# A change to a kernel

A Trainium2 kernel in Tile. Each change is traced through the code before it is run; then its result is given, and at the end why.

## The inputs

From the reference program:

~~~python
D_MODEL = 1024
BATCH = 1
SEQ = 256
DEPTH = 2
D_MIX = D_MODEL
N_ATTN_HEADS = 8
HEAD_DIM = 64
D_ATTN = N_ATTN_HEADS * HEAD_DIM
D_LRU = D_MIX - D_ATTN
N_LRU_BLOCKS = 8
LRU_BLOCK = D_LRU // N_LRU_BLOCKS
CONV_WIDTH = 4
LRU_C = 8.0
DILATED_PATTERNS = ((128, 1), (512, 4), (2048, 16))
N_BUCKETS = 32
MAX_DISTANCE = 2048
D_IN = 3 * D_ATTN + 2 * D_LRU
D_FF_DENSE = 2816
N_EXPERTS = 8
TOP_K = 2
D_FF_EXPERT = 3584
N_DENSE = (DEPTH + 1) // 2
N_MOE = DEPTH // 2
DEEPNORM_ALPHA = (2.0 * DEPTH) ** 0.25
DEEPNORM_BETA = (8.0 * DEPTH) ** -0.25
LN_EPS = 1e-5
RMS_EPS = 1e-6
NEG_INF = -1e30
kernel_name = 'hybrid_rglru_dilated_attn_moe'
f32 = jnp.float32
_drawn_inputs = setup_inputs
def setup_inputs(seed: int = 0) -> dict:
    key = jax.random.key(seed)
    ks = jax.random.split(key, 24)
    nrm = lambda k, shape, scale: jax.random.normal(k, shape, f32) * scale
    a0 = jax.random.uniform(ks[9], (DEPTH, D_LRU), f32, minval=0.9, maxval=0.999)
    s0 = a0 ** (1.0 / LRU_C)
    return {
        'x': nrm(ks[0], (BATCH, SEQ, D_MODEL), 1.0),
        'w_in': nrm(ks[1], (DEPTH, D_MODEL, D_IN), D_MODEL ** -0.5),
        'conv_w': nrm(ks[2], (DEPTH, CONV_WIDTH, 1, D_LRU), CONV_WIDTH ** -0.5),
        'conv_b': nrm(ks[3], (DEPTH, D_LRU), 0.01),
        'w_a': nrm(ks[4], (DEPTH, N_LRU_BLOCKS, LRU_BLOCK, LRU_BLOCK), LRU_BLOCK ** -0.5),
        'b_a': nrm(ks[5], (DEPTH, D_LRU), 0.01),
        'w_x': nrm(ks[6], (DEPTH, N_LRU_BLOCKS, LRU_BLOCK, LRU_BLOCK), LRU_BLOCK ** -0.5),
        'b_x': nrm(ks[7], (DEPTH, D_LRU), 0.01),
        'lru_lambda': jnp.log(s0) - jnp.log1p(-s0),
        'rel_bias': nrm(ks[8], (N_BUCKETS, N_ATTN_HEADS), 0.5),
        'g_attn': 1.0 + nrm(ks[10], (DEPTH, D_ATTN), 0.02),
        'g_lru': 1.0 + nrm(ks[11], (DEPTH, D_LRU), 0.02),
        'w_out': nrm(ks[12], (DEPTH, D_MIX, D_MODEL), D_MIX ** -0.5 * DEEPNORM_BETA),
        'ln1_g': 1.0 + nrm(ks[13], (DEPTH, D_MODEL), 0.02),
        'ln1_b': nrm(ks[14], (DEPTH, D_MODEL), 0.01),
        'ln2_g': 1.0 + nrm(ks[15], (DEPTH, D_MODEL), 0.02),
        'ln2_b': nrm(ks[16], (DEPTH, D_MODEL), 0.01),
        'ffn_w_gate': nrm(ks[17], (N_DENSE, D_MODEL, D_FF_DENSE), D_MODEL ** -0.5),
        'ffn_w_up': nrm(ks[18], (N_DENSE, D_MODEL, D_FF_DENSE), D_MODEL ** -0.5),
        'ffn_w_down': nrm(ks[19], (N_DENSE, D_FF_DENSE, D_MODEL), D_FF_DENSE ** -0.5 * DEEPNORM_BETA),
        'router_w': nrm(ks[20], (N_MOE, D_MODEL, N_EXPERTS), D_MODEL ** -0.5),
        'moe_w_gate': nrm(ks[21], (N_MOE, N_EXPERTS, D_MODEL, D_FF_EXPERT), D_MODEL ** -0.5),
        'moe_w_up': nrm(ks[22], (N_MOE, N_EXPERTS, D_MODEL, D_FF_EXPERT), D_MODEL ** -0.5),
        'moe_w_down': nrm(ks[23], (N_MOE, N_EXPERTS, D_FF_EXPERT, D_MODEL), D_FF_EXPERT ** -0.5 * DEEPNORM_BETA),
    }
def setup_inputs(seed=0):
    import zlib
    import numpy as np
    out = dict(_drawn_inputs(seed))
    spreads = {}
    factors = {'b_a': 22.949, 'b_x': 8.0, 'g_attn': 6.386, 'g_lru': 11.953}
    for name, (base, spread) in spreads.items():
        noise = np.random.default_rng([zlib.crc32(name.encode()), seed]).standard_normal(out[name].shape)
        drawn = base * np.exp(spread * noise) if base else spread * noise
        out[name] = __import__('jax').numpy.asarray(drawn.astype(out[name].dtype))
    for name, factor in factors.items():
        out[name] = (out[name] * factor).astype(out[name].dtype)
    return out
~~~

## The kernel

This version passes the check below. Parts that the changes do not touch are left out, as marked.

~~~python
import math
from contextlib import ExitStack
import concourse.bass as bass
import concourse.tile as tile
from concourse import mybir
from concourse.bass import ds
from concourse._compat import with_exitstack
F32 = mybir.dt.float32
F32R = mybir.dt.float32r
I32 = mybir.dt.int32
AF = mybir.ActivationFunctionType
ALU = mybir.AluOpType
AX = mybir.AxisListType
P = 128
D = 1024
S = 256
H = 8
DA = 512
DIN = 2560
FD = 2816
FE = 3584
E = 8
DEPTH = 2
ALPHA = (2.0 * DEPTH) ** 0.25
LN_EPS = 1e-5
RMS_EPS = 1e-6
GELU_C = math.sqrt(2.0 / math.pi)
KC = D // P
UNSEL = 1024.0
NHI = 4
SLOT = {"wb": 0, "uc": 1, "qT": 2, "kT": 3, "rg": 4, "ig": 5, "av": 6, "th": 7, "gt": 8, "tg": 9,
# ... lines 32 to 37 stand in the diff
class WeightStream:
    def __init__(self, tc, pool, units):
        self.nc = tc.nc
        self.units = units
        self.loaded = 0
        self.n_hi = 0
        self.n_lo = 0
        self.taken = 0
# ... lines 46 to 71 stand in the diff
    def _split_tile(self, i, kind):
        slot = self.ring[kind].pop(0)
        self.ring[kind].append(slot)
        return self._tile(slot, i, kind, F32R)
    def _fill(self):
        while self.free and self.loaded < len(self.units):
# ... lines 78 to 84 stand in the diff
        self.loaded += 1
        if i == 0:
            for j, (a, _) in enumerate(self._parts(i)):
                self.nc.sync.dma_start(w[a], src[a])
# ... lines 89 to 101 stand in the diff
            m = 4 if i == 0 else 2
            return [((slice(None), slice(j * k // m, (j + 1) * k // m)), None) for j in range(m)]
        return [((slice(None),), None)]
    def _hi(self):
        i = self.n_hi
        while self.loaded <= i:
            self._load()
        w = self.w[i]
        hi = self._split_tile(i, "hi")
        for a, sc in self._parts(i):
            if sc is None:
                self.nc.scalar.activation(hi[a], w[a], AF.Copy)
            else:
                self.nc.scalar.activation(hi[a], w[a], AF.Copy, scale=sc)
            if i == 0:
                self.first[1](0)
        self.hl[i] = [hi]
        self.n_hi += 1
    def _lo(self, engine=None):
        i = self.n_lo
# ... lines 122 to 134 stand in the diff
                V.scalar_tensor_tensor(lo[a], w[a], sc, hi[a].bitcast(F32),
                                       op0=ALU.mult, op1=ALU.subtract)
            if i == 0:
# ... lines 138 to 155 stand in the diff
        while self.n_lo <= i:
            self._lo()
        self.taken += 1
        self.ahead(look)
        return self.hl.pop(i)
@with_exitstack
def trunk(ctx, tc, x, xT, w_in, w_out, prm, wbd, rb, ohc, cst, ln1_g, ln1_b, ln2_g, ln2_b,
          ffn_w_gate, ffn_w_up, ffn_w_down, router_w, moe_w_gate, moe_w_up, moe_w_down, out):
    nc = tc.nc
    V, A, T, G = nc.vector, nc.scalar, nc.tensor, nc.gpsimd
    base = ctx.enter_context(tc.tile_pool(name="base", bufs=1))
    ps = ctx.enter_context(tc.tile_pool(name="ps", bufs=1, space=bass.MemoryType.PSUM))
    dram = ctx.enter_context(tc.tile_pool(name="dram", bufs=1, space=bass.MemoryType.DRAM))
    ctx.enter_context(tc.manual_schedule())
    cnt = [0]
    def sm(shape=None):
        cnt[0] += 1
        t = ps.tile([P, 512], F32, name=f"sm{cnt[0]}", tag="sm", bufs=4)
        if shape:
            t = t.rearrange("p (a b) -> p a b", a=shape)
        return t
    bank_pool = [None, None]
    def banks():
        if bank_pool[0] is not None:
            bank_pool[0].close()
        cnt[0] += 1
        bank_pool[0] = ExitStack()
        bank_pool[1] = bank_pool[0].enter_context(
            tc.tile_pool(name=f"banks{cnt[0]}", bufs=1, space=bass.MemoryType.PSUM, reuse_waits="tile"))
    def halves():
        cnt[0] += 1
        return [bank_pool[1].tile([P, 512], F32, name=f"acc{cnt[0]}_{i}", tag="acc", bufs=4) for i in range(2)]
    def big(shape=None):
        cnt[0] += 1
        t = bank_pool[1].tile([P, 1024], F32, name=f"big{cnt[0]}", tag="big", bufs=2)
        if shape:
            t = t.rearrange("p (a b) -> p a b", a=shape)
        return t
    def mm(o, l, r, first, last):
        T.matmul(o, l, r, start=first, stop=last)
    units = []
    TS = [slice(0, P), slice(P, S)]
    HS = [slice(0, 512), slice(512, 1024)]
    def prm_col(L, i, c):
        j = L * 72 + i * 4 + c
        return prms[:, j:j + 1]
    def ln_col(L, which, gb, k):
# ... lines 203 to 209 stand in the diff
        for i, c in enumerate((4, 6, 0, 2)):
# ... lines 211 to 216 stand in the diff
            unit(ffn_w_gate[fp], 8)
            unit(ffn_w_up[fp], 8)
            if fp > 0:
# ... lines 220 to 236 stand in the diff
    mx_stack = ExitStack()
    lnq = mx_stack.enter_context(tc.tile_pool(name="lnq", bufs=1))
    mpool = mx_stack.enter_context(tc.tile_pool(name="mpool", bufs=1))
    prms = lnq.tile([P, 144], F32, name="prms")
    all_units()
    U = WeightStream(tc, wpool, units)
    mxp = ctx.enter_context(tc.tile_pool(name="mxp", bufs=1, side="right"))
    xh = mxp.tile([P, KC, S], F32R, name="xh", tag="xh")
    xl = mxp.tile([P, KC, S], F32R, name="xl", tag="xl")
    ax = mxp.tile([P, 2, D], F32, name="ax", tag="ax")
    csts = base.tile([P, 384], F32, name="csts")
    ident = csts[:, 0:128]
    iota = csts[:, 128:256]
    jmask = csts[:, 256:384].rearrange("p (t a b) -> p t a b", t=2, a=8)
    setup = mpool.tile([P, 1024], F32, name="setup", tag=f"m4_{SLOT['setup']}")
# ... lines 252 to 261 left out
    V.tensor_scalar(onesr, ones[:, 0:1].to_broadcast([P, P]), 1.0, None, op0=ALU.mult)
    bias_t = mxp.tile([P, H, S], F32, name="bias_t", tag="bias_t")
    rw = lnq.tile([P, KC, E], F32, name="rw")
    def row_bcast(v):
        return bass.AP(tensor=v.tensor, offset=v.offset, ap=[[0, P], [1, D]])
    def ln_params(g, b, L):
        tg = lnq.tile([P, D], F32, name=f"lng{cnt[0]}", tag="lng")
        tb = lnq.tile([P, D], F32, name=f"lnb{cnt[0]}", tag="lnb")
        cnt[0] += 1
        nc.sync.dma_start(tg, row_bcast(g[L]))
        nc.sync.dma_start(tb, row_bcast(b[L]))
        return tg, tb
    def rsqrt(o, ms, eps, scale):
        V.tensor_scalar(o, ms, scale, eps, op0=ALU.mult, op1=ALU.add)
        G.tensor_tensor(out=o, in0=o, in1=mhalf, op=ALU.pow)
    class LayerNorm:
        def __init__(self, r, gb, o):
            self.r, self.gb, self.o = r, gb, o
            self.st = lnp.tile([P, 2, 6], F32, name=f"st{cnt[0]}", tag="st", bufs=2)
            self.mv = lnp.tile([P, 2], F32, name=f"mv{cnt[0]}", tag="mv", bufs=2)
            cnt[0] += 1
        def stats(self, hf):
            V.bn_stats(self.st[:, hf, :], self.r[:, HS[hf]])
# ... lines 285 to 300 left out
    def run(mms, between={}):
# ... lines 302 to 305 left out
    xt = [rt.tile([P, D], F32, name=f"xt{t}") for t in range(2)]
# ... lines 307 to 331 left out
        for _ in range(n):
# ... lines 333 to 341 left out
    U.first = (x_load, x_split)
    U.after = {2: bias_loads, 3: small_loads}
# ... lines 344 to 351 left out
        G.tensor_scalar(zv, lam, 1.0, 0.0, op0=ALU.mult, op1=ALU.max)
        G.tensor_tensor(out=ev, in0=ev, in1=zv, op=ALU.add)
        A.activation(ev, ev, AF.Exp, scale=-1.0)
        G.tensor_scalar(zv, ev, 2.0, None, op0=ALU.add)
        V.reciprocal(z2, zv)
        G.tensor_tensor(out=zv, in0=ev, in1=z2, op=ALU.mult)
        G.tensor_tensor(out=z2, in0=zv, in1=zv, op=ALU.mult)
# ... lines 359 to 362 left out
        G.tensor_tensor(out=sr, in0=sr, in1=zv, op=ALU.mult)
        G.tensor_scalar(ev, lam, -1.0, 0.0, op0=ALU.mult, op1=ALU.max)
        G.tensor_scalar(sr, sr, 2.0, None, op0=ALU.mult)
        G.tensor_tensor(out=sr, in0=sr, in1=ev, op=ALU.add)
# ... lines 367 to 375 left out
        G.tensor_tensor(out=rwg, in0=rw, in1=col(0), op=ALU.mult)
        G.tensor_tensor(out=rwt, in0=rw, in1=col(1), op=ALU.mult)
    def router_bias():
        V.tensor_reduce(out=rwb, in_=rwt.rearrange("p k e -> p e k"), op=ALU.add, axis=AX.X)
# ... lines 380 to 395 left out
    def proj_unit(p, w, o):
        wh, wl = w
        for c in range(2):
            cs = slice(c * P, (c + 1) * P)
# ... lines 400 to 410 left out
    def first_projects(prev):
# ... lines 412 to 414 left out
        for t in range(2):
            p = sm(2)
            mms = []
            for j in range(2):
                wh, wl = w[j]
# ... lines 420 to 436 left out
        for hf in range(2):
            mm(acc[hf], lh, wh[:, HS[hf]], first, False)
            mm(acc[hf], lh, wl[:, HS[hf]], False, False)
        for hf in range(2):
            mm(acc[hf], ll, wh[:, HS[hf]], False, last)
    def mixer(L, pool, prev):
# ... lines 443 to 466 left out
        if prev is None:
            banks()
            p = big(2)
            wh, wl = U.next()
            for k in range(KC):
                for c in range(2):
                    cs = slice(c * P, (c + 1) * P)
# ... lines 474 to 498 left out
        for g, (dst, bi) in enumerate(((rg, 5), (ig, 6))):
# ... lines 500 to 512 left out
        V.tensor_tensor(out=rg, in0=av, in1=av, op=ALU.mult)
        V.scalar_tensor_tensor(th, rg, 1.0, th, op0=ALU.add, op1=ALU.mult)
        V.tensor_tensor(out=ig, in0=ig, in1=uc, op=ALU.mult)
        project_to(kT, 1, 1.0)
        A.activation(th, th, AF.Sqrt, scale=-0.25)
        V.tensor_tensor(out=ig, in0=ig, in1=th, op=ALU.mult)
# ... lines 519 to 533 left out
        for par in range(2):
            pr = slice(par * 64, par * 64 + 64)
# ... lines 536 to 563 left out
        V.tensor_scalar(tg, tg, 0.044715, 1.0, op0=ALU.mult, op1=ALU.add)
        V.tensor_tensor(out=tg, in0=tg, in1=gt, op=ALU.mult)
        A.activation(tg, tg, AF.Tanh, scale=GELU_C)
        V.scalar_tensor_tensor(gt, tg, 1.0, gt, op0=ALU.add, op1=ALU.mult)
        V.tensor_tensor(out=gt, in0=gt, in1=uc, op=ALU.mult)
        for kh in range(2):
            wh, wl = U.next(1 - kh)
            for t in range(2):
                for k in range(4):
                    kk = kh * 4 + k
# ... lines 574 to 588 left out
        V.tensor_tensor(out=Ll, in0=gt, in1=Lh.bitcast(F32), op=ALU.subtract)
# ... lines 590 to 601 left out
        G.tensor_tensor(out=tg[:, 0:2], in0=tg[:, 0:2], in1=tg[:, 2:4], op=ALU.add)
        G.tensor_tensor(out=tg[:, 0], in0=tg[:, 0], in1=tg[:, 1], op=ALU.add)
# ... lines 604 to 606 left out
        def out_l(u, mid=None):
            wh, wl = U.next(2)
            for t in range(2):
# ... lines 610 to 614 left out
                for j in range(2):
                    c = 2 * u + j
                    down_mm((p[:, 0, :], p[:, 1, :]), c == 0, c == 3, Lh[:, c, TS[t]], Ll[:, c, TS[t]],
                            wh[:, j, :], wl[:, j, :])
# ... lines 619 to 621 left out
        if L == 0:
            V.tensor_scalar(ax, ax, ALPHA, None, op0=ALU.mult)
        U.ahead(2)
        out_l(0)
        pss = sm()
# ... lines 627 to 630 left out
        U.ahead(4)
# ... lines 632 to 635 left out
        for t in range(2):
            sq = mt([P, DA], f"sq{t}")
            p = sm(8)
            for h in range(H):
                par, c = h % 2, h // 2
                hv = slice(h * 64, (h + 1) * 64)
# ... lines 642 to 645 left out
                    mm(p[:, h, :], PTb[par][:, c, :], vt[:, 1, hv], False, True)
            V.tensor_tensor(out=O[:, t], in0=p, in1=Z[:, t, :, None].to_broadcast([P, H, 64]), op=ALU.mult)
            A.activation(sq, Of[t], AF.Square, accum_out=ra[:, t:t + 1])
            rsqrt(ra[:, t:t + 1], ra[:, t:t + 1], RMS_EPS, 1.0 / DA)
        oT = []
        def o_transposes(t):
            q = sm(4)
            for c in range(4):
                T.transpose(q[:, c, :], Of[t][:, c * P:(c + 1) * P], ident)
            oT.append(q)
        out_l(1, lambda: o_transposes(0))
        o_transposes(1)
        for t in range(2):
            q = oT[t]
# ... lines 660 to 668 stand in the diff
            p = pas[t][hf] = sm()
            n = HS[hf]
            m = []
            for c in range(4):
                wh, wl = wA[c // 2]
                m.append((p, Ah[:, c, TS[t]], wh[:, c % 2, n], c == 0, False))
                m.append((p, Ah[:, c, TS[t]], wl[:, c % 2, n], False, False))
            for c in range(4):
                m.append((p, Al[:, c, TS[t]], wA[c // 2][0][:, c % 2, n], False, c == 3))
            return m
        def add(t, hf, aside=False):
            n = HS[hf]
            if aside:
                q = mt([P, 512], "aside")
                A.activation(q, pas[t][hf], AF.Copy, scale=ra[:, t:t + 1])
                G.tensor_tensor(out=r[t][:, n], in0=r[t][:, n], in1=q, op=ALU.add)
            else:
                V.scalar_tensor_tensor(r[t][:, n], pas[t][hf], ra[:, t:t + 1], r[t][:, n], op0=ALU.mult, op1=ALU.add)
        return mms, add, gb
    def dense(pool, prev):
        nfp = FD // 256
        n_split = [0]
        def split(src):
            hhl = pool.tile([P, 2, 2, S], F32R, name=f"hhl{cnt[0]}", tag=f"m4_{4 + n_split[0] % 4}")
            cnt[0] += 1
            n_split[0] += 1
            A.activation(hhl[:, 0], src, AF.Copy)
            V.tensor_tensor(out=hhl[:, 1], in0=src, in1=hhl[:, 0].bitcast(F32), op=ALU.subtract)
            return hhl
        def glu(pg, pu):
            sg = pool.tile([P, 2, S], F32, name=f"sg{cnt[0]}", tag="m2", bufs=NM2)
            A.activation(sg, pg, AF.Silu)
            V.tensor_tensor(out=sg, in0=sg, in1=pu, op=ALU.mult)
            return split(sg)
        def down(fp, t, w, hhl):
            for j in range(2):
                down_mm(acc[t], fp == 0 and j == 0, fp == nfp - 1 and j == 1,
                        hhl[:, 0, j, TS[t]], hhl[:, 1, j, TS[t]], w[0][:, j, :], w[1][:, j, :])
# ... lines 707 to 709 left out
        acc = [halves(), halves()]
        sg = pool.tile([P, 2, S], F32, name="sgx", tag="m2", bufs=NM2)
        for t in range(2):
            A.activation(sg[:, t, :], px[t][:, 0, :], AF.Silu)
            V.tensor_tensor(out=sg[:, t, :], in0=sg[:, t, :], in1=px[t][:, 1, :], op=ALU.mult)
        for fp in range(1, nfp):
            pg = project()
            if fp == 1:
                hprev = split(transpose_pair(lambda t, c: sg[:, t, c * P:(c + 1) * P]))
            pu = project()
# ... lines 720 to 726 left out
            hprev, hold = hcur, hprev
        U._lo(G)
        w = [U.next(1), U.next(0)]
        hh = [hold, hprev]
# ... lines 731 to 744 left out
        def add(t, hf, aside=False):
            n = HS[hf]
            if aside:
                q = pool.tile([P, 512], F32, name="aside", tag="m2", bufs=NM2)
                A.activation(q, acc[t][hf], AF.Copy)
                G.tensor_tensor(out=ax[:, t, n], in0=ax[:, t, n], in1=q, op=ALU.add)
            else:
                V.tensor_tensor(out=ax[:, t, n], in0=ax[:, t, n], in1=acc[t][hf], op=ALU.add)
# ... lines 753 to 769 left out
        mms, add, gb = f
        ln = [LayerNorm(ax[:, t, :], gb, xt[t]) for t in range(2)]
        for hf in range(2):
# ... lines 773 to 800 left out
    mms, add, gb = f
    ln = [LayerNorm(ax[:, t, :], gb, xt[t]) for t in range(2)]
    def center(t):
        mv = ln[t].mv
        V.bn_aggr(mv, ln[t].st)
        V.tensor_scalar(ax[:, t, HS[0]], ax[:, t, HS[0]], mv[:, 0:1], None, op0=ALU.subtract)
        rsqrt(mv[:, 1:2], mv[:, 1:2], LN_EPS, 1.0)
        V.tensor_scalar(ax[:, t, HS[1]], ax[:, t, HS[1]], mv[:, 0:1], None, op0=ALU.subtract)
    def normalise(t):
        for n in HS:
            V.scalar_tensor_tensor(xt[t][:, n], ax[:, t, n], ln[t].mv[:, 1:2], gb[0][:, n],
                                   op0=ALU.mult, op1=ALU.mult)
            G.tensor_tensor(out=xt[t][:, n], in0=xt[t][:, n], in1=gb[1][:, n], op=ALU.add)
    lg = rt.tile([P, 2, E], F32, name="lg")
    cmp = lnq.tile([P, 2, E, 2, E], F32, name="cmp")
    rank = rt.tile([P, 2, E], F32, name="rank")
    sel = rt.tile([P, 2, E], F32R, name="sel")
    def logits(t):
        p = sm()
        for k in range(KC):
            mm(p[:, 0:E], xf[k // 4][:, k % 4, TS[t]], rwg[:, k, :], k == 0, k == KC - 1)
        return p
    def select(t, p):
        V.scalar_tensor_tensor(lg[:, t, :], p[:, 0:E], ln[t].mv[:, 1:2], rwb, op0=ALU.mult, op1=ALU.add)
        le = lg[:, t, :, None].to_broadcast([P, E, E])
        lj = lg[:, t, None, :].to_broadcast([P, E, E])
        c = cmp[:, t]
        V.tensor_tensor(out=c[:, :, 0, :], in0=lj, in1=le, op=ALU.is_equal)
        V.tensor_tensor(out=c[:, :, 0, :], in0=c[:, :, 0, :], in1=jmask[:, t], op=ALU.mult)
        V.tensor_tensor(out=c[:, :, 1, :], in0=lj, in1=le, op=ALU.is_gt)
        V.tensor_reduce(out=rank[:, t, :], in_=c.rearrange("p e a j -> p e (a j)"), op=ALU.add, axis=AX.X)
        V.tensor_scalar(sel[:, t, :], rank[:, t, :], 1.5, None, op0=ALU.is_lt)
    for hf in range(2):
# ... lines 834 to 836 left out
    center(0)
    run(mms(1, 0))
    add(1, 0)
    ln[1].stats(0)
    normalise(0)
    run(mms(1, 1), {9: lambda: transpose_x(ax[:, 0, :], 0, xf_emit(0))})
    add(1, 1)
    ln[1].stats(1)
    center(1)
    transpose_x(ax[:, 0, :], 1, xf_emit(0))
    plg = logits(0)
    keep_warm(1, big())
    for q in range(2):
        transpose_x(ax[:, 1, :], q, xf_emit(1))
# ... lines 851 to 868 stand in the diff
    zs = rt.tile([P, 2], F32, name="zs")
# ... lines 870 to 903 stand in the diff
    def combine(oht, y, hf, prc):
        for t in range(2):
            p = sm()
            mm(p, oht[:, t, :], y[0], True, False)
            mm(p, oht[:, t, :], y[1], False, True)
# ... lines 909 to 1096 stand in the diff
    ln[1].stats(0)
    last_combine(1, y)
    for t in range(2):
        ln[t].stats(1)
        mv = ln[t].mv
        V.bn_aggr(mv, ln[t].st)
        V.tensor_scalar(nmean[:, t:t + 1], mv[:, 0:1], -1.0, None, op0=ALU.mult)
        rsqrt(mv[:, 1:2], mv[:, 1:2], LN_EPS, 1.0)
        for n in HS:
            A.activation(xt[t][:, n], ax[:, t, n], AF.Identity, bias=nmean[:, t:t + 1])
    for t in range(2):
        for n in HS:
            V.scalar_tensor_tensor(ax[:, t, n], xt[t][:, n], ln[t].mv[:, 1:2], gbt[:, 0, n],
                                   op0=ALU.mult, op1=ALU.mult)
            (G, V)[t].tensor_tensor(out=xt[t][:, n], in0=ax[:, t, n], in1=gbt[:, 1, n], op=ALU.add)
            (nc.sync, nc.scalar)[t].dma_start(out[t * P:(t + 1) * P, n], xt[t][:, n])
    moe_stack.close()
    bank_pool[0].close()
_NAMES = ["x", "xT", "w_in", "w_out", "prm", "wbd", "rb", "ohc", "cst", "ln1_g", "ln1_b", "ln2_g", "ln2_b",
          "ffn_w_gate", "ffn_w_up", "ffn_w_down", "router_w", "moe_w_gate", "moe_w_up", "moe_w_down"]
def _layout(i):
# ... lines 1118 to 1121 left out
    x = a["x"].reshape(S, D)
# ... lines 1123 to 1129 left out
    r["w_in"] = np.stack([np.stack([cblk(w[L], c0, 256) for c0 in (1536, 1792, 0, 256, 512, 768, 2048, 2304)] +
                                   [cblk(w[L, kh * 512:kh * 512 + 512], 1024, 512) for kh in range(2)])
                          for L in range(DEPTH)])
    r["w_out"] = np.stack([np.stack([rblk(w, c * P, 2) for c in (4, 6, 0, 2)]) for w in a["w_out"]])
    for n in ("ffn_w_gate", "ffn_w_up"):
        r[n] = np.ascontiguousarray(a[n][0].reshape(KC, P, -1, 256).transpose(2, 1, 0, 3)).reshape(-1, P, 2048)
    r["ffn_w_down"] = np.ascontiguousarray(a["ffn_w_down"][0].reshape(-1, 2, P, D).transpose(0, 2, 1, 3)) \
        .reshape(-1, P, 2048)
    for n in ("moe_w_gate", "moe_w_up"):
        r[n] = np.ascontiguousarray(a[n][0].reshape(E, 2, 4, P, -1, 512).transpose(0, 4, 1, 3, 2, 5)) \
            .reshape(E, -1, 2, P, 2048)
    r["moe_w_down"] = np.ascontiguousarray(a["moe_w_down"][0].reshape(E, -1, 2, 2, P, D).transpose(0, 1, 2, 4, 3, 5)) \
        .reshape(E, -1, 2, P, 2048)
    r["xT"] = np.ascontiguousarray(x.T.reshape(KC, P, S).transpose(1, 0, 2))
# ... lines 1144 to 1146 left out
    for L in range(DEPTH):
# ... lines 1148 to 1180 left out
def kernel(**inputs):
# ... lines 1182 to 1187 left out
    for name in _NAMES:
        v = data[name]
        arrays[f"in_{name}_dram"] = v
        args.append(nc.dram_tensor(f"in_{name}_dram", v.shape, mybir.dt.from_np(v.dtype), kind="ExternalInput").ap())
    args.append(nc.dram_tensor("out_0_dram", (S, D), F32, kind="ExternalOutput").ap())
# ... lines 1193 to 1196 left out
~~~

## The check

Each version is built for the chip and then run in the instruction-level simulator with its race detector on. The run must end, and the outputs must be finite and agree with the reference within bounds. A version can fail by a data race, a semaphore race, a deadlock, NaN or inf, wrong values, a read of memory that it has not written, or a refusal by the build. The simulator fills memory that was never written with NaN and refuses most reads of bytes that still belong to an earlier tile. Tile gives a tile its slot at its first write; tiles of one tag take their slots in the order in which the code first writes them, while other ready work may be reordered; a deadlock over slots is found when the kernel is built.

## Change 1, to the kernel above

~~~diff
--- before.py
+++ after.py
@@ -32,6 +32,8 @@
         "P10": 10, "P11": 0, "vt": 4, "Lh": 5, "Ll": 6, "PTa0": 7, "PTa1": 3, "O": 10, "Ah": 2, "Al": 1,
         "xT0": 6, "xT1": 7, "setup": 9, "xf0": 0, "xf1": 9}
 NM2 = 3
+SEQ = (None, 3, 0, 4, 1, 5, 2, 6)
+CAP = (128, 64, 128, 64, 128, 64, 64, 64)
 NW_BASE = 5
 NW_EXTRA = 5
 LOOK = 2
@@ -46,26 +48,21 @@
         self.w = {}
         self.hl = {}
         self.owner = {}
+        self.n_split = sum(u[3] for u in units)
         self.free = [(pool, f"w{j}") for j in range(NW_BASE)]
         self.ring = {p: [(pool, f"{p}{j}") for j in range(NHI)] for p in ("hi", "lo")}
         self.first = None
         self.after = {}
         self.lent = None
-        self.held = None
     def add(self, slots):
         self.free += slots
         self._fill()
-    def hold(self):
-        self.held = []
-    def release(self):
-        slots, self.held = self.held, None
-        self.add(slots)
     def lend(self, slot):
         self.lent = slot
         self.add([slot])
-    def shrink(self, kind):
-        self.free.append(self.ring[kind].pop(0))
-        self._fill()
+    def shrink(self, n):
+        for _ in range(n):
+            self.add([self.ring[kind].pop(0) for kind in ("hi", "lo")])
     def _tile(self, slot, i, kind, dt):
         k, n = self.units[i][1]
         return slot[0].tile([P, k, n], dt, name=f"{kind}{i}", tag=slot[1])
@@ -78,7 +75,9 @@
             self._load()
     def _load(self):
         i = self.loaded
-        src, dims, scale = self.units[i]
+        src, dims, scale, split = self.units[i]
+        if not split:
+            src = src()
         self.owner[i] = self.free.pop(0)
         w = self._tile(self.owner[i], i, "w", F32)
         self.w[i] = w
@@ -89,13 +88,13 @@
                 self.first[0](j + 1)
         elif i in (1, len(self.units) - 2, len(self.units) - 1):
             for j, (a, _) in enumerate(self._parts(i)):
-                self.nc.sync.dma_start(w[a], src[a] if i == 1 else src[:, j])
+                self.nc.sync.dma_start(w[a], src[a] if i == 1 else src[:, :, j])
         else:
             self.nc.sync.dma_start(w, src)
         if i in self.after:
             self.after[i]()
     def _parts(self, i):
-        _, (k, n), scale = self.units[i]
+        _, (k, n), scale, _ = self.units[i]
         if scale is not None:
             return [((slice(None), slice(j, j + 1)), scale[j]) for j in range(2)]
         if i < 2 or i >= len(self.units) - 2:
@@ -122,13 +121,10 @@
         while self.n_hi <= i:
             self._hi()
         V = engine or self.nc.vector
-        last = i >= len(self.units) - 2
         w = self.w.pop(i)
         hi = self.hl[i][0]
         lo = self._split_tile(i, "lo")
         for j, (a, sc) in enumerate(self._parts(i)):
-            if last and j == 1:
-                V = self.nc.gpsimd
             if sc is None:
                 V.tensor_tensor(out=lo[a], in0=w[a], in1=hi[a].bitcast(F32), op=ALU.subtract)
             else:
@@ -138,18 +134,27 @@
                 self.first[1](1)
         self.hl[i].append(lo)
         self.n_lo += 1
+        self._freed(i)
+    def _freed(self, i):
         slot = self.owner.pop(i)
         if slot == self.lent:
             self.lent = None
-        elif self.held is not None:
-            self.held.append(slot)
         else:
             self.add([slot])
+    def raw(self):
+        i = self.taken
+        while self.loaded <= i:
+            self._load()
+        self.taken += 1
+        return i, self.w.pop(i)
+    def done(self, *ids):
+        for i in ids:
+            self._freed(i)
     def ahead_hi(self, n=LOOK):
-        while self.n_hi < min(len(self.units), self.taken + n):
+        while self.n_hi < min(self.n_split, self.taken + n):
             self._hi()
     def ahead(self, n=LOOK):
-        while self.n_lo < min(len(self.units), self.taken + n):
+        while self.n_lo < min(self.n_split, self.taken + n):
             self._lo()
     def next(self, look=LOOK):
         i = self.taken
@@ -203,7 +208,7 @@
         j = L * 72 + 40 + which * 16 + gb * 8 + k
         return prms[:, j:j + 1]
     def unit(src, k, scale=None):
-        units.append((src.rearrange("p (k n) -> p k n", k=k), (k, 2048 // k), scale))
+        units.append((src.rearrange("p (k n) -> p k n", k=k), (k, 2048 // k), scale, True))
     def mixer_units(L):
         for i in range(10):
             unit(w_in[L, i], 8 if i < 8 else 4)
@@ -211,6 +216,20 @@
             unit(w_out[L, i], 2, [prm_col(L, 8 + (c + j) // 4, (c + j) % 4) for j in range(2)])
     NB = FE // 512
     blocks = [(e, b) for e in range(E) for b in range(NB)]
+    expert_id = {0: 0}
+    def expert_of(s):
+        if s not in expert_id:
+            expert_id[s] = nc.values_load(
+                idi[0:1, s - 1:s], engines=[mybir.EngineType.SP], min_val=1, max_val=E - 1,
+                skip_runtime_bounds_check_because="the ranks of experts 1 to 7 are a permutation of 0 to 6")
+        return expert_id[s]
+    def moe_unit(w, s, b, half, k):
+        def src():
+            e = expert_of(s)
+            if s == 0:
+                return w[e, b, half].rearrange("p (k n) -> p k n", k=k)
+            return w[ds(e, 1), b, half].rearrange("o p (k n) -> p (o k) n", k=k)
+        units.append((src, (k, 2048 // k), None, False))
     def all_units():
         mixer_units(0)
         for fp in range(FD // 256):
@@ -220,17 +239,18 @@
                 unit(ffn_w_down[fp - 1], 2)
         unit(ffn_w_down[FD // 256 - 1], 2)
         mixer_units(1)
-        for i, (e, b) in enumerate(blocks):
+        for i, (s, b) in enumerate(blocks):
             for w in (moe_w_gate, moe_w_up):
                 for kh in range(2):
-                    unit(w[e, b, kh], 4)
+                    moe_unit(w, s, b, kh, 4)
             if i > 0:
-                e1, b1 = blocks[i - 1]
                 for j in range(2):
-                    unit(moe_w_down[e1, b1, j], 2)
+                    moe_unit(moe_w_down, *blocks[i - 1], j, 2)
         for hf in range(2):
-            src = moe_w_down[E - 1, NB - 1].rearrange("u p (j d) -> p u j d", j=2)[:, :, :, HS[hf]]
-            units.append((src, (4, 512), None))
+            def src(hf=hf):
+                w = moe_w_down[ds(expert_of(E - 1), 1), NB - 1]
+                return w.rearrange("o u p (j d) -> p (o u) j d", j=2)[:, :, :, HS[hf]]
+            units.append((src, (4, 512), None, False))
     wpool = ctx.enter_context(tc.tile_pool(name="wpool", bufs=1))
     lnp = ctx.enter_context(tc.tile_pool(name="lnp", bufs=1))
     rt = ctx.enter_context(tc.tile_pool(name="rt", bufs=1))
@@ -660,9 +680,8 @@
             A.activation(Ah[:, :, TS[t]], q, AF.Copy)
             out_r(t)
             V.tensor_tensor(out=Al[:, :, TS[t]], in0=q, in1=Ah[:, :, TS[t]].bitcast(F32), op=ALU.subtract)
-        if L == DEPTH - 1:
-            U.hold()
-        U._lo(G)
+        if L < DEPTH - 1:
+            U._lo(G)
         wA = [U.next(0), U.next(0)]
         pas = [[None, None], [None, None]]
         def mms(t, hf):
@@ -851,18 +870,15 @@
     keep_warm(2, big())
     normalise(1)
     select(0, plg)
-    U._hi()
     select(1, logits(1))
     keep_warm(7, big())
-    U.ahead_hi(4)
+    U.shrink(NHI)
     mx_stack.close()
     banks()
     ep = moe_stack.enter_context(tc.tile_pool(name="ep", bufs=1, reuse_waits="tile"))
     U.add([(ring_stack.enter_context(tc.tile_pool(name=f"wx{j}", bufs=1, side="right", reuse_waits="tile")), "w")
            for j in range(NW_EXTRA)])
     U.lend((mxp, "ax"))
-    U.release()
-    U._lo(G)
     pr = rt.tile([P, 2, E], F32, name="pr")
     pos = rt.tile([P, 2, E], F32, name="pos")
     mxl = rt.tile([P, 2], F32, name="mxl")
@@ -870,34 +886,50 @@
     nmean = rt.tile([P, 2], F32, name="nmean")
     cntf = rt.tile([P, 1], F32, name="cntf")
     cnti = rt.tile([1, 1], I32, name="cnti")
+    cnt8 = ep.tile([P, E], F32, name="cnt8")
+    cap8 = ep.tile([P, E], F32, name="cap8")
+    rank7 = ep.tile([P, E - 1], F32, name="rank7")
+    cmp7 = ep.tile([P, E - 1, 2, E - 1], F32, name="cmp7")
+    perm = ep.tile([P, E - 1, E - 1], F32, name="perm")
+    tmp7 = ep.tile([P, E - 1, E - 1], F32, name="tmp7")
+    id7 = ep.tile([P, E - 1], F32, name="id7")
+    posq = ep.tile([P, 2, E], F32, name="posq")
+    prq = ep.tile([P, 2, E], F32, name="prq")
+    idi = ep.tile([1, E - 1], I32, name="idi")
     pp = sm()
     mm(pp[:, 0:2 * E], trir, sel.rearrange("p t e -> p (t e)"), True, False)
     mm(pp[:, E:2 * E], onesr, sel[:, 0, :], False, True)
     keep_warm(3, halves()[0])
     V.tensor_copy(pos, pp[:, 0:2 * E].rearrange("p (t e) -> p t e", t=2))
     selv = sel.bitcast(F32)
-    def one_hot(pool, posc, name):
-        oh = pool.tile([P, 2, P], F32, name=name, tag="oh")
+    def one_hot(pool, posc, name, T=P, bufs=1):
+        oh = pool.tile([P, 2, P // T, T], F32, name=name, tag="oh", bufs=bufs)
         for t in range(2):
-            V.tensor_scalar(oh[:, t, :], iota, posc(t), None, op0=ALU.is_equal)
+            V.tensor_scalar(oh[:, t], iota[:, None, 0:T].to_broadcast([P, P // T, T]), posc(t), None,
+                            op0=ALU.is_equal)
         return oh
-    def gather(oh, dst):
-        for q in range(2):
-            p = sm(4)
-            for j in range(4):
-                k = q * 4 + j
+    def gather(oh, dst, T=P):
+        n = 512 // T
+        for q in range(KC // n):
+            p = sm()[:, 0:n * T].rearrange("p (a b) -> p a b", a=n)
+            for j in range(n):
+                k = q * n + j
                 for t in range(2):
-                    mm(p[:, j, :], xt[t][:, k * P:(k + 1) * P], oh[:, t, :], t == 0, t == 1)
-            dst(q, p)
+                    mm(p[:, j, :], xt[t][:, k * P:(k + 1) * P], oh[:, t, 0, :], t == 0, t == 1)
+            dst(slice(q * n, q * n + n), p)
     def transposed_one_hot(pool, oh, name):
         p = sm()
         for t in range(2):
-            T.transpose(p[:, t * P:(t + 1) * P], oh[:, t, :], ident)
+            T.transpose(p[:, t * P:(t + 1) * P], oh[:, t].rearrange("p c n -> p (c n)"), ident)
         oht = pool.tile([P, 2, P], F32R, name=name, tag="oht")
         V.tensor_copy(oht, p[:, 0:2 * P].rearrange("p (t n) -> p t n", t=2))
         return oht
     def y_split(pool, a, name, tags=("y0", "y1")):
-        y = [pool.tile([P, 512], F32R, name=f"{name}{i}", tag=tags[i]) for i in range(2)]
+        if tags is None:
+            y = pool.tile([P, 2, 512], F32R, name=name, tag="g", bufs=2)
+            y = [y[:, i, :] for i in range(2)]
+        else:
+            y = [pool.tile([P, 512], F32R, name=f"{name}{i}", tag=tags[i]) for i in range(2)]
         A.activation(y[0], a, AF.Copy)
         V.tensor_tensor(out=y[1], in0=a, in1=y[0].bitcast(F32), op=ALU.subtract)
         return y
@@ -909,188 +941,209 @@
             V.scalar_tensor_tensor(ax[:, t, HS[hf]], p, prc(t), ax[:, t, HS[hf]], op0=ALU.mult, op1=ALU.add)
     st = {}
     ohe = {}
-    def expert_one_hot(e):
-        ohe[e] = one_hot(ep, lambda t: pos[:, t, e:e + 1], f"oh{e}")
-    def start_expert(e):
-        gh = ep.tile([P, KC, P], F32R, name=f"gh{e}", tag="gh")
-        gl = ep.tile([P, KC, P], F32R, name=f"gl{e}", tag="gl")
-        def dst(q, p):
-            a = slice(q * 4, q * 4 + 4)
-            A.activation(gh[:, a, :], p, AF.Copy)
-            V.tensor_tensor(out=gl[:, a, :], in0=p, in1=gh[:, a, :].bitcast(F32), op=ALU.subtract)
-        gather(ohe[e], dst)
-        st[e] = (gh, gl)
-    def moe_project(gh, gl, between=None, look=LOOK):
-        p = sm()
+    def expert_one_hot(s):
+        ohe[s] = one_hot(ep, lambda t: (pos if s == 0 else posq)[:, t, s:s + 1], f"oh{s}", CAP[s], 2)
+    def start_expert(s):
+        g = ep.tile([P, KC, CAP[s]], F32, name=f"g{s}", tag="g", bufs=2)
+        def dst(a, p):
+            A.activation(g[:, a, :], p, AF.Copy)
+        gather(ohe[s], dst, CAP[s])
+        st[s] = g
+    def moe_project(s, g, between=None):
+        T_ = CAP[s]
+        C = P // T_
+        n = 512 // C
+        p = sm()[:, 0:n]
         for kh in range(2):
-            wh, wl = U.next(look if kh else LOOK)
+            i, w = U.raw()
             if kh == 1 and between is not None:
                 between()
             for k in range(4):
                 kk = kh * 4 + k
-                mm(p, gh[:, kk, :], wh[:, k, :], kk == 0, False)
-                mm(p, gh[:, kk, :], wl[:, k, :], False, False)
-                mm(p, gl[:, kk, :], wh[:, k, :], False, kk == KC - 1)
+                for c in range(C):
+                    mm(p[c * T_:(c + 1) * T_, :], g[:, kk, :], w[:, k, c * n:(c + 1) * n], kk == 0, kk == KC - 1)
+            U.done(i)
         return p
     acc = {}
-    def transpose_block(e, b, h):
+    def transpose_block(s, b, h):
+        nj = 4 * CAP[s] // P
         p = sm(4)
-        for j in range(4):
+        for j in range(nj):
             T.transpose(p[:, j, :], h[:, j * P:(j + 1) * P], ident)
-        if (e, b) == blocks[-1]:
-            hh, hl = [ep.tile([P, KC, P], F32R, name=f"{n}x", tag=n)[:, 0:4, :] for n in ("gh", "gl")]
-        else:
-            hh, hl = [ep.tile([P, 4, P], F32R, name=f"{n}{e}_{b}", tag=n) for n in ("hh", "hl")]
-        A.activation(hh, p, AF.Copy)
-        V.tensor_tensor(out=hl, in0=p, in1=hh.bitcast(F32), op=ALU.subtract)
-        return hh, hl
-    def down_block(e, b, h, hh, hl, between=None):
+        ht = ep.tile([P, nj, P], F32, name=f"ht{s}_{b}", tag="ht")
+        A.activation(ht, p[:, 0:nj, :], AF.Copy)
+        return ht
+    def down_block(s, b, ht):
         if b == 0:
-            acc[e] = halves()
-        a = acc[e]
-        for u in range(2):
-            wh, wl = U.next(LOOK if between is None else 1 - u)
-            if u == 1 and between is not None:
-                U.ahead(1)
-                between()
-            for j in range(2):
-                c = u * 2 + j
-                first = b == 0 and c == 0
-                last = b == NB - 1 and c == 3
-                for hf in range(2):
-                    mm(a[hf], hh[:, c, :], wh[:, j, HS[hf]], first, False)
-                    mm(a[hf], hh[:, c, :], wl[:, j, HS[hf]], False, False)
-                for hf in range(2):
-                    mm(a[hf], hl[:, c, :], wh[:, j, HS[hf]], False, last)
-    def finish_expert(e):
-        oht = transposed_one_hot(ep, ohe[e], f"oht{e}")
+            acc[s] = halves()
+        a = acc[s]
+        T_ = CAP[s]
+        C = P // T_
+        i0, w0 = U.raw()
+        if C == 1:
+            for u in range(2):
+                i, w = (i0, w0) if u == 0 else U.raw()
+                for j in range(2):
+                    c = u * 2 + j
+                    for hf in range(2):
+                        mm(a[hf], ht[:, c, :], w[:, j, HS[hf]], b == 0 and c == 0, b == NB - 1 and c == 3)
+                U.done(i)
+            return
+        i1, w1 = U.raw()
+        for j in range(2):
+            for hf in range(2):
+                for c, w in enumerate((w0, w1)):
+                    r = slice(c * T_, (c + 1) * T_)
+                    mm(a[hf][r], ht[:, j, r], w[:, j, HS[hf]], b == 0 and j == 0, b == NB - 1 and j == 1)
+        U.done(i0, i1)
+    def finish_expert(s):
+        oht = transposed_one_hot(ep, ohe[s], f"oht{s}")
         for hf in range(2):
-            y = y_split(ep, acc[e][hf], f"y{e}_{hf}_")
+            y = y_split(ep, acc[s][hf], f"y{s}_{hf}_")
             yield
-            combine(oht, y, hf, lambda t: pr[:, t, e:e + 1])
+            combine(oht, y, hf, lambda t: prq[:, t, s:s + 1])
     expert_one_hot(0)
     V.tensor_reduce(out=mxl, in_=lg, op=ALU.max, axis=AX.X, negate=True)
     for t in range(2):
         A.activation(pr[:, t, :], lg[:, t, :], AF.Exp, bias=mxl[:, t:t + 1])
     A.activation(zs, mxl, AF.Silu)
-    U.ahead(4)
     start_expert(0)
     def route_weights():
         pc = sm()
         for t in range(2):
             mm(pc[:, 0:E], onesr, sel[:, t, :], t == 0, t == 1)
-        V.tensor_reduce(out=cntf, in_=pc[:, 0:E], op=ALU.max, axis=AX.X)
-        V.tensor_copy(cnti, cntf[0:1, 0:1])
+        V.tensor_copy(cnt8, pc[:, 0:E])
+        n = E - 1
+        le = cnt8[:, 1:E, None].to_broadcast([P, n, n])
+        lj = cnt8[:, None, 1:E].to_broadcast([P, n, n])
+        V.tensor_tensor(out=cmp7[:, :, 0, :], in0=lj, in1=le, op=ALU.is_equal)
+        V.tensor_tensor(out=cmp7[:, :, 0, :], in0=cmp7[:, :, 0, :], in1=jmask[:, 0, 1:E, 1:E], op=ALU.mult)
+        V.tensor_tensor(out=cmp7[:, :, 1, :], in0=lj, in1=le, op=ALU.is_gt)
+        V.tensor_reduce(out=rank7, in_=cmp7.rearrange("p e a j -> p e (a j)"), op=ALU.add, axis=AX.X)
+        for s in range(1, E):
+            V.tensor_scalar(perm[:, s - 1, :], rank7, float(SEQ[s]), None, op0=ALU.is_equal)
+        V.tensor_scalar(id7, iota[:, 1:E], UNSEL, None, op0=ALU.add)
+        V.tensor_tensor(out=tmp7, in0=perm, in1=id7[:, None, :].to_broadcast([P, n, n]), op=ALU.mult)
+        V.tensor_reduce(out=id7, in_=tmp7, op=ALU.add, axis=AX.X)
+        V.tensor_copy(idi, id7[0:1, :])
         V.tensor_tensor(out=pr, in0=pr, in1=selv, op=ALU.mult)
         V.tensor_reduce(out=zs, in_=pr, op=ALU.add, axis=AX.X)
         V.reciprocal(zs, zs)
         V.tensor_tensor(out=pr, in0=pr, in1=zs[:, :, None].to_broadcast([P, 2, E]), op=ALU.mult)
+        for src, dst in ((pos, posq), (pr, prq)):
+            V.tensor_copy(dst[:, :, 0:1], src[:, :, 0:1])
+            for t in range(2):
+                V.tensor_tensor(out=tmp7, in0=perm, in1=src[:, t, None, 1:E].to_broadcast([P, n, n]), op=ALU.mult)
+                V.tensor_reduce(out=dst[:, t, 1:E], in_=tmp7, op=ALU.add, axis=AX.X)
+        V.memset(cap8[:, 0:1], float(CAP[0]))
+        V.tensor_scalar(cap8[:, 1:E], perm[:, 0, :], float(CAP[1]), None, op0=ALU.mult)
+        for s in range(2, E):
+            V.scalar_tensor_tensor(cap8[:, 1:E], perm[:, s - 1, :], float(CAP[s]), cap8[:, 1:E],
+                                   op0=ALU.mult, op1=ALU.add)
+        V.tensor_tensor(out=cnt8, in0=cnt8, in1=cap8, op=ALU.subtract)
+        V.tensor_reduce(out=cntf, in_=cnt8, op=ALU.max, axis=AX.X)
+        V.tensor_scalar(cnti, cntf[0:1, 0:1], 0.0, None, op0=ALU.max)
     pend = None
-    for e, b in blocks:
-        gh, gl = st[e]
-        hhl = []
-        pg = moe_project(gh, gl, None if pend is None else lambda: hhl.extend(transpose_block(*pend)))
-        h = ep.tile([P, 512], F32, name=f"h{e}_{b}", tag="h")
+    for s, b in blocks:
+        g = st[s]
+        hts = []
+        pg = moe_project(s, g, None if pend is None else lambda: hts.append(transpose_block(*pend)))
+        n = 512 * CAP[s] // P
+        h = ep.tile([P, n], F32, name=f"h{s}_{b}", tag="h")
         A.activation(h, pg, AF.Silu)
-        if e == 0 and b == 0:
-            U.shrink("lo")
-        if (e, b) == (0, 0):
-            U.shrink("hi")
-        if e == 1 and b == 0:
+        if (s, b) == (0, 0):
+            route_weights()
+        if s == 1 and b == 0:
             assert U.lent is None
             ax = mxp.tile([P, 2, D], F32, name="axm", tag="ax")
             for t in range(2):
                 scaled(t)
-        if b == 1 and e > 0:
+        if b == 1 and s > 0:
             next(fin)
-        pu = moe_project(gh, gl, look=1 if (e, b) == blocks[-1] else LOOK)
+        pu = moe_project(s, g)
         V.tensor_tensor(out=h, in0=h, in1=pu, op=ALU.mult)
-        if b == NB - 1 and e + 1 < E:
-            start_expert(e + 1)
-            expert_one_hot(e)
+        if b == NB - 1 and s + 1 < E:
+            start_expert(s + 1)
         if pend is not None:
-            tail = []
-            if (e, b) == blocks[-1]:
-                down_block(*pend, *hhl, lambda: tail.extend(transpose_block(e, b, h)))
-            else:
-                down_block(*pend, *hhl)
-            if b == 1 and e > 0:
+            down_block(*pend[0:2], hts[0])
+            if b == 1 and s > 0:
                 next(fin, None)
             if b == 0:
-                fin = finish_expert(e - 1)
+                fin = finish_expert(s - 1)
                 next(fin)
-        if b == 2:
-            if e == 0:
-                route_weights()
-            expert_one_hot(min(e + 1, E - 1))
-        if (e, b) == (E - 1, 3):
+        if b == 2 and s + 1 < E:
+            expert_one_hot(s + 1)
+        if (s, b) == (E - 1, 3):
             oht_last = transposed_one_hot(ep, ohe[E - 1], f"oht{E - 1}")
-        pend = (e, b, h)
+        pend = (s, b, h)
     gbt = wpool.tile([P, 2, D], F32, name="gb2", tag=next(tag for pool, tag in U.free if pool is wpool))
     nc.sync.dma_start(gbt[:, 0, :], row_bcast(ln2_g[1]))
     nc.sync.dma_start(gbt[:, 1, :], row_bcast(ln2_b[1]))
-    hh, hl = tail
-    def last_down(hf, w, cs):
-        for c in cs:
-            mm(acc[E - 1][hf], hh[:, c, :], w[0][:, c, :], False, False)
-            mm(acc[E - 1][hf], hh[:, c, :], w[1][:, c, :], False, False)
-            mm(acc[E - 1][hf], hl[:, c, :], w[0][:, c, :], False, c == 3)
+    ht = transpose_block(*pend)
+    def last_down(hf, w, js):
+        for j in js:
+            for c in range(2):
+                r = slice(c * 64, c * 64 + 64)
+                mm(acc[E - 1][hf][r], ht[:, j, r], w[:, 2 * j + c, :], False, j == 1)
     def last_split(hf):
-        return y_split(ep, acc[E - 1][hf], f"y{E - 1}_{hf}_", (("y0", "y1"), ("hh", "hl"))[hf])
+        return y_split(ep, acc[E - 1][hf], f"y{E - 1}_{hf}_", (("y0", "y1"), None)[hf])
     def last_combine(hf, y):
-        combine(oht_last, y, hf, lambda t: pr[:, t, E - 1:E])
-    last_down(0, U.next(1), range(4))
+        combine(oht_last, y, hf, lambda t: prq[:, t, E - 1:E])
+    last_down(0, U.raw()[1], range(2))
     y = last_split(0)
-    w = U.next(0)
-    last_down(1, w, range(2))
+    w = U.raw()[1]
+    last_down(1, w, range(1))
     last_combine(0, y)
-    last_down(1, w, range(2, 4))
+    last_down(1, w, range(1, 2))
     ring_stack.close()
     mc = nc.values_load(cnti[0:1, 0:1], min_val=0, max_val=S)
-    with tc.If(mc > P):
+    with tc.If(mc > 0):
+        V.tensor_tensor(out=pos, in0=pos, in1=cap8[:, None, :].to_broadcast([P, 2, E]), op=ALU.subtract)
         with tc.For_i(0, E, 1) as e:
-            with tc.tile_pool(name="ov", bufs=1) as ov, tc.tile_pool(name="ow", bufs=2) as ow:
-                pc = ov.tile([P, 2], F32, name="pc")
-                wc = ov.tile([P, 2], F32, name="wc")
-                for src, dst in ((pos, pc), (pr, wc)):
-                    V.tensor_copy(dst[:, :, None], src[:, :, ds(e, 1)])
-                V.tensor_scalar(pc, pc, -float(P), None, op0=ALU.add)
-                oh = one_hot(ov, lambda t: pc[:, t:t + 1], "oho")
-                gx = ov.tile([P, KC, P], F32, name="gx")
-                def dst(q, p):
-                    A.activation(gx[:, q * 4:q * 4 + 4, :], p, AF.Copy)
-                gather(oh, dst)
-                oacc = halves()
-                for b in range(NB):
-                    pgu = []
-                    for w in (moe_w_gate, moe_w_up):
-                        p = sm()
-                        for kh in range(2):
-                            wt = ow.tile([P, 4, 512], F32, name=f"wo{cnt[0]}", tag="wo")
-                            nc.sync.dma_start(wt, w[ds(e, 1), b, kh].rearrange("o p (k f) -> p (o k) f", k=4))
-                            for k in range(4):
-                                kk = kh * 4 + k
-                                mm(p, gx[:, kk, :], wt[:, k, :], kk == 0, kk == KC - 1)
-                        pgu.append(p)
-                    h = ov.tile([P, 512], F32, name=f"ho{b}", tag="ho")
-                    A.activation(h, pgu[0], AF.Silu)
-                    V.tensor_tensor(out=h, in0=h, in1=pgu[1], op=ALU.mult)
-                    p = sm(4)
-                    for j in range(4):
-                        T.transpose(p[:, j, :], h[:, j * P:(j + 1) * P], ident)
-                    hT = ov.tile([P, 4, P], F32, name=f"hT{b}", tag="hT")
-                    A.activation(hT, p, AF.Copy)
-                    for u in range(2):
-                        wt = ow.tile([P, 2, D], F32, name=f"wd{b}_{u}", tag="wo")
-                        nc.sync.dma_start(wt, moe_w_down[ds(e, 1), b, u].rearrange("o p (k d) -> p (o k) d", k=2))
-                        for j in range(2):
-                            c = u * 2 + j
-                            for hf in range(2):
-                                mm(oacc[hf], hT[:, c, :], wt[:, j, hf * 512:(hf + 1) * 512],
-                                   b == 0 and c == 0, b == NB - 1 and c == 3)
-                oht = transposed_one_hot(ov, oh, "ohto")
-                for hf in range(2):
-                    combine(oht, y_split(ov, oacc[hf], f"yo{hf}_"), hf, lambda t: wc[:, t:t + 1])
+            for rnd in range(2):
+                with tc.tile_pool(name=f"ov{rnd}", bufs=1) as ov, tc.tile_pool(name=f"ow{rnd}", bufs=2) as ow:
+                    pc = ov.tile([P, 2], F32, name=f"pc{rnd}")
+                    wc = ov.tile([P, 2], F32, name=f"wc{rnd}")
+                    for src, dst in ((pos, pc), (pr, wc)):
+                        V.tensor_copy(dst[:, :, None], src[:, :, ds(e, 1)])
+                    if rnd:
+                        V.tensor_scalar(pc, pc, -float(P), None, op0=ALU.add)
+                    oh = one_hot(ov, lambda t: pc[:, t:t + 1], f"oho{rnd}")
+                    gx = ov.tile([P, KC, P], F32, name=f"gx{rnd}")
+                    def dst(a, p):
+                        A.activation(gx[:, a, :], p, AF.Copy)
+                    gather(oh, dst)
+                    oacc = halves()
+                    for b in range(NB):
+                        pgu = []
+                        for w in (moe_w_gate, moe_w_up):
+                            p = sm()
+                            for kh in range(2):
+                                wt = ow.tile([P, 4, 512], F32, name=f"wo{cnt[0]}", tag="wo")
+                                nc.sync.dma_start(wt, w[ds(e, 1), b, kh].rearrange("o p (k f) -> p (o k) f", k=4))
+                                for k in range(4):
+                                    kk = kh * 4 + k
+                                    mm(p, gx[:, kk, :], wt[:, k, :], kk == 0, kk == KC - 1)
+                            pgu.append(p)
+                        h = ov.tile([P, 512], F32, name=f"ho{rnd}_{b}", tag="ho")
+                        A.activation(h, pgu[0], AF.Silu)
+                        V.tensor_tensor(out=h, in0=h, in1=pgu[1], op=ALU.mult)
+                        p = sm(4)
+                        for j in range(4):
+                            T.transpose(p[:, j, :], h[:, j * P:(j + 1) * P], ident)
+                        hT = ov.tile([P, 4, P], F32, name=f"hT{rnd}_{b}", tag="hT")
+                        A.activation(hT, p, AF.Copy)
+                        for u in range(2):
+                            wt = ow.tile([P, 2, D], F32, name=f"wd{rnd}_{b}_{u}", tag="wo")
+                            nc.sync.dma_start(wt, moe_w_down[ds(e, 1), b, u].rearrange("o p (k d) -> p (o k) d", k=2))
+                            for j in range(2):
+                                c = u * 2 + j
+                                for hf in range(2):
+                                    mm(oacc[hf], hT[:, c, :], wt[:, j, hf * 512:(hf + 1) * 512],
+                                       b == 0 and c == 0, b == NB - 1 and c == 3)
+                    oht = transposed_one_hot(ov, oh, f"ohto{rnd}")
+                    for hf in range(2):
+                        combine(oht, y_split(ov, oacc[hf], f"yo{rnd}_{hf}_"), hf, lambda t: wc[:, t:t + 1])
     ln = [LayerNorm(ax[:, t, :], None, None) for t in range(2)]
     ln[0].stats(0)
     y = last_split(1)
~~~

### Trace

**Step 1. Hunks in order.**
- `SEQ` and `CAP` are new: slot s takes the expert of count rank `SEQ[s]` and holds `CAP[s]` tokens.
- `WeightStream`: units gain a fourth field, `hold`/`release` go, `shrink(n)` frees hi/lo pairs, and `raw`/`done` hand out unsplit F32 weights. The final two units' DMA uses `src[:, :, j]`.
- `expert_of`/`moe_unit`: the expert number is a register loaded on SP from `idi`.
- Mixer tail: `U._lo(G)` runs only for layer 0.
- After routing: `U.shrink(NHI)`, with no splits of MoE weights.
- New `ep` tiles: `cnt8` to `idi`, `posq`, `prq`. Tags `g` (bufs=2) and `ht` replace `gh, gl, hh, hl`, and `oh` goes to bufs=2.
- `moe_project`, `transpose_block`, `down_block`, `last_down` become F32 and, where `CAP` is 64, work on two packed 64-row halves; `gather` takes a width T.
- Overflow: condition `mc > 0`, `pos` less `cap8`, two rounds of 128.

**Step 2. Unit order against consumption.** Units per block are gate 2, up 2, then the previous block's down 2. The loop takes two, two, then `down_block(*pend[0:2], hts[0])` takes two. Trip (0,0) takes four. Trip (7,6) takes four plus the down of (7,5). Two `U.raw()` follow for the last halves. The orders match.

**Step 3. Does any split run past `n_split`?** `ahead` and `ahead_hi` are bounded by `self.n_split`. Of the printed unbounded calls, `U._lo(G)` in the mixer is guarded by `L < DEPTH - 1`, and the one in `dense` has mixer 1 ahead of it. Both mixers' `U.next` counts end on the last split unit. Lines 627 to 635 are left out, except `U.ahead(4)`, which is bounded.

**Step 4. Is `idi` written before `values_load` reads it?** Slots number 5 + 8 + 5 + 1 lent = 19. Expert 0 spans 28 + 12 = 40 units before slot 1's first. `route_weights()` is called at (0,0) after two units are taken, so at most 24 MoE units are loaded. Slot 1's load is emitted much later. `V.tensor_copy(idi, id7[0:1, :])` precedes it in code, and Tile orders the SP read after it. SP waiting there cannot block Vector, because `route_weights` needs no slot 1 weight.

**Step 5. Are the expert numbers 1 to 7?** `id7 = iota[:, 1:E] + UNSEL` requires iota to be column − 1024. The filling of `csts` is left out, but the old overflow line compared `pos` with `iota` using the same sentinel scheme, which agrees with that. `perm[:, s-1, :]` marks the expert of rank `SEQ[s]`. SEQ holds 3,0,4,1,5,2,6, a permutation of 0 to 6, and ties are broken with `jmask[:, 0, 1:E, 1:E]`. Each sum has one nonzero term, so it is exact. `tmp7` is complete before `id7` is overwritten by the reduce.

**Step 6. Lent slot and shrunk rings.** `U.lend((mxp, "ax"))` fills at once, because earlier adds drain `free`. The lent unit is the 22nd, consumed near block 3 of expert 0. `assert U.lent is None` at (1,0) holds. The hi/lo slots are refilled after `run(mms(1, 1))` is emitted, so each DMA waits for those readers.

**Step 7. Packed projection, CAP 64.** C = 2, n = 256. `p[0:64]` receives f columns 0:256 and `p[64:128]` receives 256:512, over kk = 0..7. Both halves use start at kk = 0. Would one start clear the other's bits? The Trainium skill's PSUM page limits the clear to the written 32-partition quadrants of the bank. The halves occupy quadrants 0,1 and 2,3, so neither loses its bits. Operands are F32 on both sides, 128 contraction rows, with output starting at 0 or 64: legal column tiles.

**Step 8. Packed down.** `h` is [128, 256] and nj = 2. `ht[:, j, r]` holds f = c·256 + j·128 + row. Unit u holds rows u·256 + j·128 + row, so pairing c with `w0`/`w1` is right. `acc` carries two partial sums. `one_hot` repeats the T columns P//T times, so its transpose sums both halves in `combine`. Starts are b = 0, j = 0 per half, again in disjoint quadrants.

**Step 9. Last units.** `w[:, 0:2] = src[:, :, 0]` gives index 2·j + u. `last_down` reads `w[:, 2 * j + c, :]`, with c as u. Stop is at j = 1. CAP[7] is 64, matching the fixed 64.

**Step 10. Tag rotation.** `oh`: slot 2's tile is made at (1,2), and slot 0's last read is `finish_expert(0)` at (1,0). Slot 3's comes at (2,2), after slot 1's read at (2,0). `g`: two live, and the final `y` with tag `g` takes g6's place. `h` is transposed by `between` before the next Silu writes it. `ht` is read by `down_block` before the next transpose evacuation. No cycle is found.

**Step 11. Space.** Old `ep`: 4096·2 + 2048·3 + 1024·2 + 4096 = 20480. New: g 8192, h 2048, ht 2048, oh 2048, oht 1024, y 4096 = 19456, plus small tiles padded to about 1152, giving 20608. Growth is 128 bytes. The other visible large tiles at this point are wpool 106496, mxp 32768, wx 40960, xt 8192. With ep that is 209024, and csts 1536 and rt smalls near 480 bring it to 211040 against about 212992. Some `base` tiles are left out, so the total cannot be closed. A 128-byte growth is a small residual risk.

**Step 12. Overflow path.** `pos - cap8` puts held tokens below −1024, so none matches; the rest start at −1024. Cap 64 leaves at most 192, and two rounds of 128 cover it. Unselected positions stay nonnegative and never match. `cap8` is written on all eight columns, through `cap8[:, 0:1]` and `cap8[:, 1:E]`.

**Step 13. Accumulators in overflow.** `acc` has bufs=4, and `acc[E-1][1]` is still live for `last_split(1)` after the If. Two `halves()` are now in the body. Round 0 takes slots that expert 6 gave up. Does round 1 need the live bank? Tile hands out slots from those free. Round 0's tiles are released after its `y_split` reads, which come before round 1's writes, and `acc[E-1][0]` is also free. Under a strict rotation this would block; the free pool closes it.

**Step 14. Routing weights.** `prq` and `posq` get column 0 by copy and 1 to 7 by reduce, before the first reads at (0,2) and (1,0). `pr` is normalised first. `cnti` takes the maximum with 0, within `min_val=0`.

**Step 15. Weighing.** No certain fault is found. The riskiest new access is SP's read of `idi` feeding `ds(e, 1)`, closed by `V.tensor_copy(idi, id7[0:1, :])` emitted some 16 units ahead of need. Remaining doubts are round 1's accumulator slots and the small space growth. The forecast is that the version passes.

Verdict before the run: it passes the check (chance of passing: 77 in 100).

### Result

The version deadlocked.

~~~text
DeadlockException: Deadlock detected!
Tile acc364_0_7616 (needed by I-7568, BassTileConditionalBlock from kernel.py::1100) is waiting for a slot of tag 'acc' of pool 'banks133' (bufs=4); only 1 of that tag's slots is held (by acc340_1_7221), but this control-flow block can't start until as many are free as its body uses.
If the tiles on a line above must be live at the same time, raise bufs= for their tag or give some of them another tag.
  line 1246, in kernel: with tile.TileContext(nc) as tc:
~~~

## Trying a fix

The message says that the block of line 1100, the overflow `tc.If`, cannot start: it wants as many `acc` slots free as its body uses. Change 1 put `oacc = halves()` inside `for rnd in range(2)`, so the body names four `acc` tiles where it named two. The tag has bufs=4. Counting `cnt` from acc340 (made at trip (7,1)) gives 21 more `sm` tiles up to the `tc.If` and two in the gather, so acc364 is round 0's pair. The held acc340_1 is `acc[E - 1][1]`, which `last_split(1)` reads only after the block. Three slots are free and four are wanted. Step 13 counted releases within the body, but the block reserves at its start. A repair must lower the body's count to three or fewer. PSUM is full, so bufs cannot rise. One pair shared by both rounds suffices.

~~~diff
--- before.py
+++ after.py
@@ -1101,4 +1101,5 @@
         V.tensor_tensor(out=pos, in0=pos, in1=cap8[:, None, :].to_broadcast([P, 2, E]), op=ALU.subtract)
         with tc.For_i(0, E, 1) as e:
+            oacc = halves()
             for rnd in range(2):
                 with tc.tile_pool(name=f"ov{rnd}", bufs=1) as ov, tc.tile_pool(name=f"ow{rnd}", bufs=2) as ow:
@@ -1114,5 +1115,4 @@
                         A.activation(gx[:, a, :], p, AF.Copy)
                     gather(oh, dst)
-                    oacc = halves()
                     for b in range(NB):
                         pgu = []
~~~

The body then names two `acc` tiles, as before the change, against three free slots, so the block can start with acc340_1 still held. Round 1 opens each bank again with a start matmul, which must wait for round 0's `y_split` reads of the same tile; Tile orders that. The `sm` demand was already at its limit and is met. The risk left is a second fault hidden by the deadlock, in the nested pools or the packed matmuls. Chance of passing: 77 in 100.

The patched version passed the check.

The run confirms that the block starts once its body makes one pair. It does not show whether the overflow body was executed, and the patched version was not run on a chip. The patch cures the fault for the check. It gives up separate accumulators, so round 1's first down matmuls wait for round 0's `y_split` reads. "A repair must lower the body's count" is false: reading `acc[E - 1][1]` out by `last_split(1)` before the `If` would free the fourth slot.

## Why change 1 failed

The message gives the rule for a tag with a tile live across the block which the block itself does not use, as `acc` has here: a control-flow block starts only when as many slots of that tag are free as its body makes tiles, whatever it releases inside. Here 2 · 2 = 4 were asked for, and 4 − 1 = 3 could be free. Under this kernel's `tc.manual_schedule()` the slot's last reader stays behind the block, so each waits for the other. Before the change the overflow body had one `halves()`, and 2 + 1 = 3 fitted in four.

On a chip. The build stops while the instructions are being ordered, so no program exists and nothing reaches a chip.

The trace in hindsight. Step 13 found the place and closed it wrongly. It answered "Tile hands out slots from those free" and "the free pool closes it", without checking how an `If` is scheduled. Everything inside an `If` is scheduled as a discrete unit, which should have prompted a count for the whole block. The printed code held every term: `bufs=4`, two tiles per `halves()`, `range(2)`, and `last_split(1)` after the block.

Smaller statements are false too, and no fault came of them. Step 3's "Both mixers' `U.next` counts end on the last split unit" holds only for mixer 1, since the dense units, which are split too, follow mixer 0. Step 12's "Unselected positions stay nonnegative" fails once `cap8` is subtracted: a position of 0 becomes −64 or −128, and 128 less in round 1. That is still above the −1024 to −897 that `iota` holds by step 5's reading, so it never matches. Step 14 puts the first read of `prq` at (1,0), but `finish_expert` yields before `combine`, so the read is at (1,1), still after `route_weights()`. Step 15 still named round 1's accumulator slots among its remaining doubts.

To carry over. When a body inside a Tile control-flow block is repeated by a Python loop, take each tag that has a tile live across the block which the block itself does not use, count all the tiles of that tag that the whole block makes, add those live across it, and compare with `bufs`; reuse within the block does not lower the number that must be free at its start. A tag with nothing live across may exceed `bufs`: the passing body takes `sm`, with `bufs=4`, far more than four times.
